# A change to a kernel

A Trainium2 kernel in raw Bass. Each change is traced through the code before it is run; then its result is given, and at the end why.

## The inputs

From the reference program:

~~~python
D_MODEL = 1024
BATCH = 1
SEQ = 512
DEPTH = 2
EPS = 1e-6
NEG_INF = -1e30
FORCED_SCORE = 1e9
NSA_HEADS = 8
NSA_KV_GROUPS = 2
NSA_HEAD_DIM = 64
CMP_BLOCK = 32
CMP_STRIDE = 16
CMP_HIDDEN = 256
SEL_BLOCK = 64
SEL_TOP_N = 16
WINDOW = 512
NSA_Q_BLOCK = 64
MLA_HEADS = 8
MLA_Q_RANK = 256
MLA_KV_RANK = 128
MLA_NOPE_DIM = 64
MLA_ROPE_DIM = 32
MLA_V_DIM = 64
ROPE_THETA = 10000.0
ATTN_Q_BLOCK = 128
REL_BUCKETS = 32
REL_MAX_DIST = 128
CONV_WIDTH = 3
D_FF = 2816
N_EXPERTS = 8
TOP_K = 2
D_FF_EXPERT = 1408
MOE_ROW_BLOCK = 256
NSA_Q_W = NSA_HEADS * NSA_HEAD_DIM
NSA_KV_W = NSA_KV_GROUPS * NSA_HEAD_DIM
NSA_GATE_W = NSA_HEADS * 3
EVEN_IN_SIZES = (NSA_Q_W,) + (NSA_KV_W,) * 6 + (NSA_GATE_W, MLA_Q_RANK, MLA_KV_RANK, MLA_ROPE_DIM)
EVEN_IN_W = sum(EVEN_IN_SIZES)
MIX_OUT_W = NSA_HEADS * NSA_HEAD_DIM + MLA_HEADS * MLA_V_DIM
DEPTH_2 = 1
CHUNK = 64
D_MIX = D_MODEL
LRU_WIDTH = D_MIX // 4
LRU_HEADS = 4
LRU_HEAD_DIM = LRU_WIDTH // LRU_HEADS
CONV_WIDTH_2 = 4
def setup_inputs(seed=0):
    out = dict(first_inputs(seed))
    for name, value in second_inputs(seed + 1).items():
        if name != "x":
            out[name + "_2"] = value
    return out
def setup_inputs(seed=0):
    import zlib
    import numpy as np
    out = dict(_drawn_inputs(seed))
    spreads = {}
    factors = {'nsa_q_norm': 6.854,
     'nsa_k_norm': 3.498,
     'mla_cq_norm': 3.376,
     'mla_ckv_norm': 3.224,
     'mla_q_norm': 4.216,
     'mla_k_norm': 4.639,
     'moe_b_router': 2.858,
     'norm1_g_2': 3.114,
     'lru_ba_2': 64.0,
     'lru_bx_2': 22.343,
     'lru_norm_g_2': 15.873,
     'fox_qnorm_g_2': 7.646,
     'fox_knorm_g_2': 7.891,
     'fox_norm_g_2': 14.781,
     'rwkv_w2_2': 8.0,
     'rwkv_a0_2': 5.802,
     'rwkv_kk_2': 145.45,
     'rwkv_ka_2': 6.065,
     'rwkv_ln_g_2': 33.444,
     'rwkv_ln_b_2': 35.089,
     'norm2_g_2': 3.843,
     'router_gb_2': 36.051,
     'router_eb_2': 37.465,
     'conv_b_2': 2.739}
    for name, (base, spread) in spreads.items():
        noise = np.random.default_rng([zlib.crc32(name.encode()), seed]).standard_normal(out[name].shape)
        drawn = base * np.exp(spread * noise) if base else spread * noise
        out[name] = jnp.asarray(drawn.astype(out[name].dtype))
    for name, factor in factors.items():
        out[name] = (out[name] * factor).astype(out[name].dtype)
    return out
~~~

## The kernel

This version passes the check below. Parts that the changes do not touch are left out, as marked.

~~~python
import math
from contextlib import ExitStack, contextmanager
import numpy as np
import concourse.bass as bass
from concourse import mybir
F32 = mybir.dt.float32
F32R = mybir.dt.float32r
ALU = mybir.AluOpType
ACT = mybir.ActivationFunctionType
AX = mybir.AxisListType
P = 128
SEQ, DM = 512, 1024
NT = SEQ // P
KD = DM // P
# ... lines 15 to 23 left out
class Steps:
    def __init__(self, eng, sem):
        self.eng, self.sem, self.n = eng, sem, 0
# ... lines 27 to 32 left out
def norm_transpose(nc, C, x, gain, xnT, xs, name, loads=None, gain_loaded=None):
# ... lines 34 to 78 left out
        rows = mem.enter_context(nc.sbuf_tensor(name + "_rows", [P, SEQ], F32))
# ... lines 80 to 120 left out
            nc.vector.tensor_copy(rows[0:n, :], PS[0:n, 0, :]).then_inc(s["copied"], 1)
# ... lines 122 to 141 left out
def products(nc, C, name, jobs, ready=None, chained=False, loads=None):
# ... lines 143 to 169 left out
def norm_features(nc, C, name, groups, eps=EPS):
    B = 4
    G = len(groups)
    batches = [range(a, min(a + B, G)) for a in range(0, G, B)]
    with ExitStack() as mem, stage(nc, name, "squared summed logged rstd steps normed") as (block, s):
        sq = mem.enter_context(nc.sbuf_tensor(name + "_sq", [P, 4, SEQ], F32))
        rs = mem.enter_context(nc.sbuf_tensor(name + "_rs", [P, 2 * B, SEQ], F32))
        tt = mem.enter_context(nc.sbuf_tensor(name + "_tt", [P, 2, SEQ], F32))
        ec = mem.enter_context(nc.sbuf_tensor(name + "_eps", [P, 1], F32))
# ... lines 179 to 182 left out
        def part(ap):
# ... lines 184 to 195 left out
                    nc.gpsimd.tensor_tensor(sq[rows, m % 4, 0:n], src, src, ALU.mult).then_inc(s["squared"], 1)
# ... lines 197 to 250 left out
def attention(nc, C, name, jobs, loads=None, beside=None):
# ... lines 252 to 254 left out
    with ExitStack() as mem, stage(
# ... lines 256 to 264 left out
        if loads is not None:
            @block.sync
            def _(sp):
                loads(sp, s) if beside else loads(sp)
        if beside:
            @block.gpsimd
            def _(pool):
                beside.pool(pool, s)
        @block.tensor
# ... lines 274 to 281 stand in the diff
                ins = nc.tensor.matmul(PS[:, u % 3, 0:(i + 1) * P], q[:, i * P:(i + 1) * P], k[:, 0:(i + 1) * P],
                                       start=True, stop=job["extra"] is None)
                if job["extra"] is not None:
                    ins = nc.tensor.matmul(PS[:, u % 3, 0:(i + 1) * P], job["extra"][0], job["extra"][1][:, 0:(i + 1) * P],
                                           start=False, stop=True)
# ... lines 287 to 304 left out
                        nc.tensor.matmul(PS[job["rows"], bank, :], job["first"][0], job["first"][1], start=True, stop=False)
                for kb in range(NT):
                    for n, job in enumerate(both):
                        ins = nc.tensor.matmul(PS[job["rows"], bank, kb * P:SEQ], job["v"](kb), pT[:, (2 * m + n) % 4, kb, kb * P:SEQ],
                                               start=kb == 0 and start and job["first"] is None, stop=kb == NT - 1 and stop)
# ... lines 310 to 362 left out
        def _(dve):
# ... lines 364 to 399 left out
            done = 0
# ... lines 401 to 466 left out
def split_features(nc, C, name, xnT, xL, xH, jobs, plain=(), chained=False, loads=None, wH=None):
    RH = 2
    NP = len(plain)
    with ExitStack() as mem, stage(nc, name, "made taken steps x_high x_split high split") as (block, s):
# ... lines 471 to 513 left out
        def _(dve):
            steps = Steps(dve, s["steps"])
            def low(j):
# ... lines 517 to 520 left out
                nc.vector.tensor_tensor(xL[:, k], xnT[:, k], f32(xH[:, k]), ALU.subtract).then_inc(s["x_split"], 1)
# ... lines 522 to 538 left out
def gated_parts(nc, C, name, xnT, x, parts, F, wg, wu, wd):
    NF = F // P
    ND = 2 * NF
    UR, DR = 4, NF
    last_user = {c % UR: c for c in range(NF)}
    uses = [len(range(r, NF, UR)) for r in range(UR)]
    sems = ("xh xl up_high up_split up_free down_high down_split down_free made u_made silu hidden h_high h_split y_made y_taken "
            + " ".join(f"up{r}" for r in range(UR)) + " " + " ".join(f"down{r}" for r in range(DR)))
    with ExitStack() as mem, stage(nc, name, sems) as (block, s):
        def sb(n, shape, dt=F32R):
            return mem.enter_context(nc.sbuf_tensor(name + n, shape, dt))
# ... lines 550 to 554 left out
        upH, downH, hH, xH = sb("_upH", [P, UR, 2, KD, P]), sb("_downH", [P, DR, 512]), sb("_hH", [P, NF, SEQ]), sb("_xH", [P, KD, SEQ])
# ... lines 556 to 639 left out
        def _(dve):
# ... lines 641 to 645 left out
            with dve.Fori(0, parts) as e:
                def low(tile, whole, high, need, done):
# ... lines 648 to 680 left out
def plan_tiles(nc, mem, name, NC):
    return [mem.enter_context(nc.sbuf_tensor(name + n, shape, dt)) for n, shape, dt in
            (("_table", [P, 17], I32), ("_dests", [P, NC, NT], U32), ("_ids", [P, NT], U32))]
def plan_passes(nc, C, name, tiles, hits, NE, CAP, loads):
# ... lines 685 to 687 left out
    def sb(n, shape, m):
        return m.enter_context(nc.sbuf_tensor(name + n, shape, F32))
    with ExitStack() as m2, stage(nc, name, "zeroed masked counted steps") as (block, s):
        before, mask = sb("_before", [P, P], m2), sb("_mask", [P, NT, NE], m2)
        cnt, t, le, qi = sb("_cnt", [P, NE], m2), sb("_t", [P, 4, NE], m2), sb("_le", [P, Q, NE], m2), sb("_qi", [P, Q], m2)
        tf, place, own, at = sb("_tf", [P, Q], m2), sb("_place", [P, NT, NE], m2), sb("_own", [P, NC, NT, NE], m2), sb("_at", [P, NC, NT], m2)
# ... lines 694 to 749 left out
class ExpertWeights:
    def __init__(self, nc, mem, name, F, wg, wu, wd, NW):
        self.NF, self.NW, self.HK = F // P, NW, KD // 2
        self.chunks = [(f, min(512, F - f)) for f in range(0, F, 512)]
        self.wg, self.wu, self.wd = wg, wu, wd
        self.items = [(m, c, half) for c in range(len(self.chunks)) for m in ("gate", "up") for half in range(2)]
        self.items += [("down", i, min(2, self.NF - i)) for i in range(0, self.NF, 2)]
        self.R, self.AHEAD, self.CUT = 6, 2, 2 if NW else 1
        assert len(self.items) % self.R == 0
        self.w = mem.enter_context(nc.sbuf_tensor(name + "_w", [P, self.R, self.HK * 512], F32))
        self.loaded = [nc.alloc_semaphore(f"{name}_loaded{r}") for r in range(self.R)]
# ... lines 761 to 765 left out
    def columns(self, tile, i, ring, kk):
        flat = tile[:, i % ring, 0:self.size(i)]
# ... lines 768 to 770 left out
    def load(self, sp, e, i):
        kind, c, n = self.items[i]
        flat, come = self.w[:, i % self.R, 0:self.size(i)], self.loaded[i % self.R]
# ... lines 774 to 783 left out
        for j in range(2):
            to = flat[:, j * self.size(i) // 2:(j + 1) * self.size(i) // 2]
# ... lines 786 to 789 left out
def sorted_passes(nc, C, name, x, xnT, ring, table, dests, ids, Q, NE, F, NW, OVER, weight):
# ... lines 791 to 800 left out
    part = F // NW if NW else F
    pieces = [[(max(f, j * part), min(f + n, (j + 1) * part), j) for j in range(max(NW, 1)) if max(f, j * part) < min(f + n, (j + 1) * part)]
              for f, n in chunks]
    NI, S = len(items), 3 if OVER else 4
    after = lambda offset, last=NI - 1: {min(4 * c + offset, last): c for c in range(NC)}
# ... lines 806 to 814 left out
    sems = ("issued sorted idx_come x_come xg_high xg_low xg_over gathered gathered_over high split used free silu hid hid_over "
            "turned turned_over hT_high hT_done hTo_done o_act o_dve o_free stored cw steps " + " ".join(f"got{t}" for t in range(NT)))
    with ExitStack() as mem, stage(nc, name, sems) as (block, s):
        def sb(n, shape, dt=F32R):
            return mem.enter_context(nc.sbuf_tensor(name + n, shape, dt))
# ... lines 820 to 1136 left out
    C = Consts()
    C.PS = mem.enter_context(nc.psum_tensor("PS", [P, 8, 512], F32))
    C.ident = mem.enter_context(nc.sbuf_tensor("ident", [P, P], F32))
    C.ones = mem.enter_context(nc.sbuf_tensor("ones", [P, P], F32))
    C.ones64 = mem.enter_context(nc.sbuf_tensor("ones64", [P, P], F32))
    C.causal = mem.enter_context(nc.sbuf_tensor("causal", [P, P], F32))
    C.one = mem.enter_context(nc.sbuf_tensor("one", [P, 1], F32))
# ... lines 1144 to 1160 left out
NH, HD = 8, 64
# ... lines 1162 to 1179 left out
    half = ROT // 2
# ... lines 1181 to 1187 left out
def mixer_even(nc, C, D, x, xnT):
    with ExitStack() as mem:
        def sb(name, shape, m=mem):
            return m.enter_context(nc.sbuf_tensor("ev_" + name, shape, F32))
        yT = sb("yT", [P, 8, SEQ])
# ... lines 1193 to 1208 left out
        loaded = {n: nc.alloc_semaphore("ev_loaded_" + n) for n in "gx small x tables scratch bias zero w0 w1 w2 w3 w4 cmp mla rope".split()}
        pieces = [(Q0, KC0), (KC0, KS0), (KS0, KW0), (KW0, CQ0), (CQ0, EV_W)]
        with ExitStack() as memB:
# ... lines 1212 to 1217 left out
            with ExitStack() as memW:
                W = sb("W", [P, KD, EV_W], memW)
                WL = low_alias(nc, "ev_W_low", [P, KD, EV_W])
                win = D["ev_w_in"][0].rearrange("(p k) n -> p k n", k=KD)
                small = 0
# ... lines 1223 to 1236 left out
                def load_rest(sp):
                    nonlocal small
                    smalls = [(gcq[:, :], D["mla_cq_norm"][0].rearrange("(k p) -> p k", p=P)),
# ... lines 1240 to 1249 left out
                    small = 16 * len(smalls)
# ... lines 1251 to 1445 left out
        qz = xnT
# ... lines 1447 to 1470 left out
        jobs = []
# ... lines 1472 to 1534 left out
def mixer_odd(nc, C, D, x, xnT):
    TAPS = 3
    with ExitStack() as mem:
        def sb(name, shape, m=mem):
            return m.enter_context(nc.sbuf_tensor("od_" + name, shape, F32))
        yT = sb("yT", [P, 8, SEQ])
        yL = low_alias(nc, "od_yT_low", [P, 8, SEQ])
        gx, taps = sb("gx", [P, KD]), sb("taps", [P, TAPS, 8])
        memW = mem.enter_context(ExitStack())
        cg, cu, conv = sb("cg", [P, SEQ], memW), sb("cu", [P, 2, SEQ + TAPS - 1], memW), sb("conv", [P, 2, SEQ], memW)
        W = sb("W", [P, KD, 3 * DM], memW)
        WL = low_alias(nc, "od_W_low", [P, KD, 3 * DM])
        xH = memW.enter_context(nc.sbuf_tensor("od_xH", [P, KD, SEQ], F32R))
        loaded = {n: nc.alloc_semaphore("od_loaded_" + n) for n in "gx small w0 w1 w2 w3".split()}
        win = D["od_w_in"][0].rearrange("(p k) (s n) -> p k s n", k=KD, s=3)
# ... lines 1550 to 1583 left out
        jobs = []
# ... lines 1585 to 1602 left out
def make_index(nc, name, mem, n):
    index, low = (mem.enter_context(nc.sbuf_tensor(name + s, [P, NT, n], F32)) for s in ("_index", "_low"))
# ... lines 1605 to 1612 left out
def two_of(nc, C, name, mem, scores, n, picked=None):
    def sb(s, shape):
        return mem.enter_context(nc.sbuf_tensor(name + s, shape, F32))
    index, low = make_index(nc, name + "_index", mem, n)
# ... lines 1617 to 1636 left out
def moe_top2(nc, C, D, x, xnT):
    NE, F = D["moe_w_gate"].shape[1], D["moe_w_gate"].shape[3]
# ... lines 1639 to 1641 left out
    with ExitStack() as mem:
        def sb(name, shape, m=mem):
            return m.enter_context(nc.sbuf_tensor("moe_" + name, shape, F32))
        loaded, kept = nc.alloc_semaphore("moe_loaded"), nc.alloc_semaphore("moe_kept")
# ... lines 1646 to 1648 left out
        with ExitStack() as front:
# ... lines 1650 to 1659 left out
            Q = plan_passes(nc, C, "moe_plan", tiles, [one, two], NE, P + 32, lambda sp: sp.wait_ge(kept, 16 * NT))
# ... lines 1661 to 1663 left out
def ffn(nc, C, D, x, xnT):
    with ExitStack() as mem:
        gx = mem.enter_context(nc.sbuf_tensor("ffn_gx", [P, KD], F32))
# ... lines 1667 to 1675 left out
        F = D["ffn_w_gate"].shape[2] // parts
# ... lines 1677 to 1679 left out
def moe_groups(nc, C, D, x, xnT):
    NE, F = D["exp_w_gate_2"].shape[1], D["exp_w_gate_2"].shape[3]
    NG = D["router_gw_2"].shape[2]
# ... lines 1683 to 1685 left out
    with ExitStack() as mem:
        def sb(name, shape, m=mem):
            return m.enter_context(nc.sbuf_tensor("hm_" + name, shape, F32))
        loaded, kept = nc.alloc_semaphore("hm_loaded"), nc.alloc_semaphore("hm_kept")
        ring = ExpertWeights(nc, mem, "hm_pass", PG * F, lambda e, c: gv[e, c], lambda e, c: uv[e, c], lambda e: dv[e], PG)
        tiles = plan_tiles(nc, mem, "hm_plan", 1)
        with ExitStack() as front:
# ... lines 1693 to 1701 left out
            index, low = make_index(nc, "hm_index", front, NG)
# ... lines 1703 to 1736 left out
            Q = plan_passes(nc, C, "hm_plan", tiles, [group], NG, P, weights_kept)
# ... lines 1738 to 1740 left out
LW, FW, RW = 256, 512, 256
XA0, GA0, FQ0, FK0, FV0, FL0, PC0, IN_W = 0, 256, 512, 1024, 1536, 2048, 2056, 2952
CHUNK = 64
SUB = 16
def wkv_masks():
    r, c = np.arange(P)[:, None], np.arange(P)[None, :]
    same = lambda n: (r // n) == (c // n)
    return np.stack([same(SUB) & (r > c), same(SUB) & (r < c), same(2 * SUB) & ~same(SUB) & (r > c),
# ... lines 1749 to 1758 stand in the diff
    XG, FQ, FK, PA, PB = 1, 2, 3, 4, 5
    piece_of = [XG] * 4 + [FQ] * 4 + [FK] * 4 + [PA] * 4 + [PB] * 3
    last_job = {p: NV + max(j for j in range(NJ) if piece_of[j] == p) for p in (XG, FQ, FK)}
    GATE, NORM = 4, 4
    sems = ("made taken x_high x_split high split steps act lam soft conv gated sigm la curve gap root lru squared summed logged rstd newton normed "
            "shifted mixed bent copied decayed placed begun")
    with ExitStack() as mem, stage(nc, "s_in", sems) as (block, s):
        def sb(n, shape, dt=F32):
            return mem.enter_context(nc.sbuf_tensor("s_in_" + n, shape, dt))
# ... lines 1768 to 1774 stand in the diff
                return PA + ORDER[j - 12] // 4, ORDER[j - 12] % 4 * P
            return piece_of[j], (j - piece_of.index(piece_of[j])) * P
        def weights(j):
            p, a = columns(j)
            return W[:, p % 2, :, a:a + P]
        def weights_low(j):
            p, a = columns(j)
            return WL[:, p % 2, :, a:a + P]
# ... lines 1783 to 1846 left out
        def _(act):
# ... lines 1848 to 1852 left out
            def roots(first, n, N):
                for g in range(first, first + n):
                    act.wait_ge(s["summed"], g + 1)
                    if g >= 4:
                        act.wait_ge(s["normed"], g - 3)
                    nc.scalar.activation(rs[:, g % 4], PS[:, NORM + g % 4, :], ACT.Ln, bias=ec[:, 0:1], scale=1.0 / N).then_inc(s["logged"], 1)
                for g in range(first, first + n):
                    act.wait_ge(s["logged"], g + 1)
                    nc.scalar.activation(rs[:, g % 4], rs[:, g % 4], ACT.Exp, scale=-0.5).then_inc(s["rstd"], 1)
# ... lines 1862 to 1864 left out
            for j in range(NJ):
# ... lines 1866 to 1876 left out
                if j == 7:
                    act.wait_ge(s["la"], 2)
                    nc.scalar.activation(flat(h[:, :, :]), flat(la[:, :, :]), ACT.Tanh).then_inc(s["curve"], 1)
                    act.wait_ge(s["curve"], 1)
                    nc.scalar.activation(flat(la[:, :, :]), flat(la[:, :, :]), ACT.Exp).then_inc(s["curve"], 1)
                if j == 8:
                    act.wait_ge(s["gap"], 1)
                    nc.scalar.activation(flat(h[:, :, :]), flat(h[:, :, :]), ACT.Sqrt).then_inc(s["root"], 1)
                    nc.scalar.activation(flat(ga[:, :, :]), flat(ga[:, :, :]), ACT.Gelu_apprx_tanh).then_inc(s["root"], 1)
                if j == 11:
# ... lines 1887 to 1903 stand in the diff
                pool.wait_ge(s["taken"], NV + 4 + g + 1)
# ... lines 1905 to 1929 stand in the diff
            def low(j):
                dve.wait_ge(s["high"], j + 1)
                nc.vector.tensor_tensor(weights_low(j), weights(j), f32(wH[:, j % RH]), ALU.subtract).then_inc(s["split"], 1)
            def x_low(k):
                dve.wait_ge(s["x_high"], k + 1)
                nc.vector.tensor_tensor(xL[:, k], xnT[:, k], f32(xH[:, k]), ALU.subtract).then_inc(s["x_split"], 1)
            def newton(gs, N):
# ... lines 1937 to 1942 left out
                for g in gs:
                    step.n += 1
                    nc.vector.scalar_tensor_tensor(out=tt[:, g % 2], in0=tt[:, g % 2], scalar=-0.5 / N, in1=rs[:, g % 4],
                                                   op0=ALU.mult, op1=ALU.mult).then_inc(s["steps"], 1)
                dve.wait_ge(s["steps"], step.n)
                for g in gs:
                    nc.vector.scalar_tensor_tensor(out=rs[:, g % 4], in0=tt[:, g % 2], scalar=1.5, in1=rs[:, g % 4],
                                                   op0=ALU.add, op1=ALU.mult).then_inc(s["newton"], 1)
                dve.wait_ge(s["newton"], gs[-1] + 1)
            def normed(gs):
# ... lines 1953 to 1960 stand in the diff
                for k in range(1, 4):
                    ins = nc.vector.scalar_tensor_tensor(out=xc[:, i], in0=xa[:, i, k:k + SEQ], scalar=taps[:, k, i:i + 1],
                                                         in1=xc[:, i], op0=ALU.mult, op1=ALU.add)
                    if k < 3:
                        step(ins)
# ... lines 1966 to 1971 stand in the diff
            for t in range(NT):
                dve.wait_ge(s["made"], t + 1)
                nc.vector.tensor_copy(fv[:, t], PS[:, t, :]).then_inc(s["taken"], 1)
            dve.wait_ge(s["made"], NV)
            nc.vector.tensor_copy(fl[:, :], PS[0:8, 0, :]).then_inc(s["taken"], 1)
            for k in range(2):
                x_low(k)
            low(0)
# ... lines 1980 to 1987 left out
                nc.vector.tensor_copy(features[j], PS[:, n % NF, :]).then_inc(s["taken"], 1)
# ... lines 1989 to 2042 left out
def mixer_second(nc, C, D, x, xnT):
    with ExitStack() as mem:
        def sb(name, shape, m=mem):
            return m.enter_context(nc.sbuf_tensor("s_" + name, shape, F32))
        yT = sb("yT", [P, 8, SEQ])
        yL = low_alias(nc, "s_yT_low", [P, 8, SEQ])
        pm = sb("pm", [P, 7, SEQ + 1])
        cols = {}
        for n, w in (("gx", KD), ("lng", 2), ("cb", 2), ("ba", 2), ("bx", 2), ("lam", 2), ("fqg", 1), ("fkg", 1), ("fng", 4),
                     ("mu", 7), ("w0", 2), ("a0", 2), ("kk", 2), ("ka", 2), ("rk", 2), ("rlg", 2), ("rlb", 2), ("fb", 1)):
            cols[n] = sb(n, [P, w])
        taps = sb("taps", [P, 4, 2])
        wa, wx = sb("wa", [P, 2, P]), sb("wx", [P, 2, P])
        low = sb("low", [P, 3, RW])
        loaded = {n: nc.alloc_semaphore("s_loaded_" + n) for n in "gx small wfl w0 w1 w2 w3 w4 w5 wkv".split()}
# ... lines 2058 to 2064 stand in the diff
        smalls += [(cols["fkg"][a:a + HD, :], column(D["fox_knorm_g_2"][0])) for a in (0, HD)]
        smalls += [(cols["fb"][0:8, :], column(D["fox_fb_2"][0])), (cols["lam"][:, :], tiles("lru_lambda_2")), (cols["cb"][:, :], tiles("conv_b_2"))]
        smalls += [(taps[:, i], D["conv_w_2"][0, i].rearrange("(j p) -> p j", p=P)) for i in range(4)]
        for a in (0, HD):
            for i in range(2):
                smalls += [(wa[a:a + HD, i, a:a + HD], D["lru_wa_2"][0, 2 * i + a // HD]),
                           (wx[a:a + HD, i, a:a + HD], D["lru_wx_2"][0, 2 * i + a // HD])]
        smalls += [(cols[c][:, :], tiles(n)) for c, n in (
# ... lines 2073 to 2076 left out
        small = 16 * len(smalls)
        with ExitStack() as memW:
            xa, ga, fl = sb("xa", [P, 2, SEQ + 3], memW), sb("ga", [P, 2, SEQ], memW), sb("fl", [8, SEQ], memW)
            wfl, W = sb("wfl", [P, KD, 8], memW), sb("W", [P, 2, KD, 512], memW)
            WL = low_alias(nc, "s_W_low", [P, 2, KD, 512])
            with stage(nc, "s_load", "x") as (block, s):
# ... lines 2083 to 2086 left out
                def _(dve):
                    nc.vector.memset(wa[:, :, :], 0.0)
                    nc.vector.memset(wx[:, :, :], 0.0)
                    nc.vector.memset(xa[:, :, 0:3], 0.0)
                    nc.vector.memset(pm[:, :, 0:1], 0.0)
            def first_pieces(sp):
                for i in (0, 1):
                    a, b = pieces[i]
                    sp.dma_start(W[:, i], win[:, :, a:b]).then_inc(loaded[f"w{i}"], 16)
                    if i == 0:
                        sp.dma_start(wfl[:, :, :], win[:, :, FL0:FL0 + 8]).then_inc(loaded["wfl"], 16)
# ... lines 2098 to 2117 stand in the diff
        spare = [t[:, :, :].rearrange("p t (h c) -> p t h c", h=4) for t in (fq, fk, fk_even, fv)]
        rwkv(nc, C, D, yT, xnT, pm, cols, prep, spare, At, Bt, Kt, Rt, al, gl, bonus, eLx, enL, eL, masks)
        memF.close()
        wout = sb("wout", [P, 8, DM])
        woutL = low_alias(nc, "s_wout_low", [P, 8, DM])
        add_projection(nc, C, "s_out", yT, yL, wout, woutL, x, D["w_out_2"][0].rearrange("(k p) n -> p k n", p=P))
        nc.clear_and_free_semaphores(list(loaded.values()))
        nc.all_engine_barrier(sem_only=True)
def paired(nc, C, name, jobs, first=None):
    with stage(nc, name, "made taken steps") as (block, s):
        PS = C.PS
        @block.tensor
        def _(pe):
            for n, (after, items, take) in enumerate(jobs):
# ... lines 2132 to 2140 left out
                ins.then_inc(s["made"], 1)
        @block.vector
        def _(dve):
            steps = Steps(dve, s["steps"])
            if first is not None:
                first(dve, steps)
            for n, (after, items, take) in enumerate(jobs):
                dve.wait_ge(s["made"], n + 1)
# ... lines 2149 to 2158 stand in the diff
    def flat(self, tile):
        return tile[:, :, :].rearrange("p a b -> p (a b)")
    def sync(self, sp, s, masks, D):
        sp.dma_start(masks[:, :, :], D["wkv_masks"].rearrange("m p c -> p m c")).then_inc(self.loaded, 16)
        sp.dma_start(self.restart[:, :], D["chunk_restart"]).then_inc(self.loaded, 16)
    def pool(self, pool, s):
        g, p, flat = self.nc.gpsimd, self.p, self.flat
# ... lines 2166 to 2189 stand in the diff
        done(g.tensor_tensor(self.al[:, :, :], self.al[:, :, :], p[:, 2:4], ALU.mult), "keyed", 1)
        pool.wait_ge(s["grown"], 3)
        g.tensor_tensor(self.Rt[:, :, :], p[:, 0:2], self.eL[:, :, :], ALU.mult)
        g.tensor_tensor(flat(self.Bt), flat(self.Bt), flat(self.enL), ALU.mult)
        g.tensor_tensor(flat(self.Kt), flat(self.al), flat(self.enL), ALU.mult)
        for m in range(4):
            pool.wait_ge(s["stored"], m + 1)
            if m == 1:
                pool.wait_ge(s["bonused"], 2)
            if m == 3:
                pool.wait_ge(s["normsum"], 1)
            g.tensor_tensor(self.squares[m], self.yT[:, 2 + m], self.yT[:, 2 + m], ALU.mult).then_inc(s["squared"], 1)
    def tensor(self, pe, s, u):
        t, PS, p, low, C = self.nc.tensor, self.C.PS, self.p, self.low, self.C
        if u == 0:
            for bank, i, part, rows in ((5, 0, 0, slice(0, 32)), (6, 1, 0, slice(0, 32)), (7, 0, 1, slice(32, 64)), (4, 1, 1, slice(32, 64))):
                t.matmul(PS[:, bank, :], low[rows, part, i * P:(i + 1) * P], p[rows, 6], start=True, stop=True).then_inc(s["first_low"], 1)
        if u == 2:
            pe.wait_ge(s["gates"], 2)
            for i in range(2):
                t.matmul(PS[:, 5 + i, :], low[HD:P, 2, i * P:(i + 1) * P], p[HD:P, 6], start=True, stop=True).then_inc(s["opened"], 1)
        if u == 3:
            pe.wait_ge(s["gates"], 4)
        if u == 6:
            pe.wait_ge(s["glc"], 2)
            pe.wait_ge(s["kk"], 3)
            for i in range(2):
# ... lines 2217 to 2229 stand in the diff
                ins = t.matmul(PS[:, 7, :], C.ones[:, :], self.squares[m], start=m == 0, stop=False)
            ins.then_inc(s["normsum"], 1)
    def tensor_end(self, pe, s):
        for m in (2, 3):
            pe.wait_ge(s["squared"], m + 1)
            ins = self.nc.tensor.matmul(self.C.PS[:, 7, :], self.C.ones[:, :], self.squares[m], start=False, stop=m == 3)
        ins.then_inc(s["normsum"], 1)
    def scalar(self, act, s, u):
        a, PS, flat, cols = self.nc.scalar, self.C.PS, self.flat, self.cols
        if u == 1:
            for n, (bank, dst, i, b) in enumerate(((5, self.enL, 0, "w0"), (6, self.enL, 1, "w0"), (7, self.al, 0, "a0"), (4, self.al, 1, "a0"))):
                act.wait_ge(s["first_low"], n + 1)
# ... lines 2242 to 2251 left out
        if u == 13:
            act.wait_ge(s["grown"], 2)
            a.activation(flat(self.eL), flat(self.eL), ACT.Exp).then_inc(s["grown"], 1)
    def scalar_end(self, act, s):
        act.wait_ge(s["normsum"], 2)
        act.wait_ge(s["unit"], 1)
        self.nc.scalar.activation(self.rs[:, 0], self.C.PS[:, 7, :], ACT.Ln, bias=self.ec[:, 0:1], scale=1.0 / FW).then_inc(s["nlog"], 1)
        act.wait_ge(s["nlog"], 1)
        self.nc.scalar.activation(self.rs[:, 0], self.rs[:, 0], ACT.Exp, scale=-0.5).then_inc(s["nroot"], 1)
    def vector(self, dve, s, u):
        v, PS, flat, cols, p = self.nc.vector, self.C.PS, self.flat, self.cols, self.p
        At, al, bonus = self.At, self.al, self.bonus
# ... lines 2264 to 2273 stand in the diff
        if u == 3:
            dve.wait_ge(s["gates"], 2)
            v.tensor_scalar(flat(self.enL), flat(self.enL), -math.exp(-0.5), None, ALU.mult).then_inc(s["steps_d"], 1)
        if u == 4:
            for i in range(2):
                dve.wait_ge(s["opened"], i + 1)
                v.tensor_copy(self.gl[:, i], PS[:, 5 + i, :]).then_inc(s["glc"], 1)
        if u in (5, 6):
            dve.wait_ge(s["steps_d"], 2)
            dve.wait_ge(self.loaded, 32)
            v.tensor_tensor_scan(self.eL[:, u - 5], self.restart[:, :], self.enL[:, u - 5], 0.0, ALU.mult, ALU.add).then_inc(s["cum"], 1)
# ... lines 2285 to 2310 stand in the diff
        dve.wait_ge(s["nroot"], 1)
        self.nc.vector.scalar_tensor_tensor(out=self.rs[:, 1], in0=self.C.PS[:, 7, :], scalar=FW * EPS, in1=self.rs[:, 0], op0=ALU.add, op1=ALU.mult)
    def finish_norm(self, dve, step):
        v, y, t = self.nc.vector, self.rs[:, 0], self.rs[:, 1]
        step(v.scalar_tensor_tensor(out=t, in0=t, scalar=-0.5 / FW, in1=y, op0=ALU.mult, op1=ALU.mult))
        step(v.scalar_tensor_tensor(out=y, in0=t, scalar=1.5, in1=y, op0=ALU.add, op1=ALU.mult))
        for m in range(4):
            v.scalar_tensor_tensor(out=self.yT[:, 2 + m], in0=self.yT[:, 2 + m], scalar=self.cols["fng"][:, m:m + 1], in1=y,
                                   op0=ALU.mult, op1=ALU.mult)
def rwkv(nc, C, D, yT, xnT, pm, cols, prep, spare, At, Bt, Kt, Rt, al, gl, bonus, eLx, enL, eL, masks):
    PR, HH = 2, 4
    with ExitStack() as mem:
        def sb(name, shape, m=mem):
            return m.enter_context(nc.sbuf_tensor("rw_" + name, shape, F32))
        p = pm[:, :, 1:]
        with ExitStack() as m:
# ... lines 2327 to 2337 left out
            S = sb("S", [P, 9, PR, HD], m)
# ... lines 2339 to 2387 left out
            def level(make):
                done = len(jobs)
# ... lines 2390 to 2396 left out
            done = len(jobs)
# ... lines 2398 to 2413 left out
            done = len(jobs)
# ... lines 2415 to 2461 left out
            done = len(jobs)
# ... lines 2463 to 2491 left out
def two_blocks(nc, D, out):
    stored = nc.alloc_semaphore("out_stored")
    with ExitStack() as mem:
        x = mem.enter_context(nc.sbuf_tensor("x", [P, NT, DM], F32))
        xnT = mem.enter_context(nc.sbuf_tensor("xnT", [P, KD, SEQ], F32))
        xL = low_alias(nc, "xnT_low", [P, KD, SEQ])
        C = make_consts(nc, mem)
        C.xL = xL
# ... lines 2500 to 2502 left out
        C.slots = {n: dram(n + "_slots", [a, 1], U32) for n, a in most.items()}
        C.made_rows = {n: dram(n + "_made", [a, DM]) for n, a in most.items()}
        C.token_rows = {n: dram(n + "_tokens", [SEQ, DM]) for n in most}
        C.token_weights = dram("hm_pass_token_weights", [SEQ, 4])
# ... lines 2507 to 2521 left out
    arrays, D = {}, {}
    for name, a in list(inputs.items()) + [(n, f()) for n, f in CONSTANTS.items()]:
        arrays[f"in_{name}"] = np.ascontiguousarray(a)
        D[name] = nc.dram_tensor(f"in_{name}", arrays[f"in_{name}"].shape, F32, kind="ExternalInput").ap()
# ... lines 2526 to 2529 left out
~~~

## The check

Each version is built for the chip and then run in the instruction-level simulator with its race detector on. The run must end, and the outputs must be finite and agree with the reference within bounds. A version can fail by a data race, a semaphore race, a deadlock, NaN or inf, wrong values, a read of memory that it has not written, or a refusal by the build. The simulator fills memory that was never written with NaN and refuses most reads of bytes that still belong to an earlier tile.

## Change 1, to the kernel above

~~~diff
--- before.py
+++ after.py
@@ -274,8 +274,6 @@
         def _(pe):
             def scores(u):
                 job, i = jobs[u // NT], u % NT
-                if beside and i == 0:
-                    pe.wait_ge(s["queried"], u // NT + 1)
                 if u >= 3:
                     pe.wait_ge(s["exped"], u - 2)
                 q, k = job["q"], job["k"]
@@ -1749,10 +1747,10 @@
                      same(CHUNK) & ~same(2 * SUB) & (r > c), same(CHUNK) & (r < c), same(CHUNK) & (r <= c)]).astype(np.float32)
 def chunk_restart():
     return np.broadcast_to((np.arange(SEQ) % CHUNK != 0).astype(np.float32), (P, SEQ)).copy()
-def second_inputs(nc, C, D, xnT, xH, win, W, WL, wfl, loaded, pieces, small, smalls, cols, taps, wa, wx, xa, ga, fq, fk, fk_even, fv, fl, pm, yT, decay):
+def second_inputs(nc, C, D, xnT, xH, win, W, WL, wfl, loaded, pieces, small, smalls, cols, taps, wa, wx, xa, ga, fq, fq_even, fk, fk_even, fv, fl, pm, yT, decay):
     xL, PS = C.xL, C.PS
     RH, NF, NV = 3, 4, NT + 1
-    ORDER = (6, 2, 3, 0, 1, 4, 5)
+    ORDER = (2, 3, 0, 1, 6, 4, 5)
     features = ([xa[:, i, 3:] for i in range(2)] + [ga[:, i] for i in range(2)] + [fq[:, i] for i in range(4)]
                 + [fk[:, i] for i in range(4)] + [pm[:, i, 1:] for i in ORDER])
     NJ = len(features)
@@ -1768,7 +1766,7 @@
         wH = sb("wH", [P, RH, KD, P], F32R)
         xc, r, i_, la, h = (sb(n, [P, 2, SEQ]) for n in ("xc", "r", "i", "la", "h"))
         lc, lf, ones_row = sb("lc", [P, 6, 2]), sb("lf", [8, SEQ]), sb("one_row", [8, SEQ])
-        sq, rs, tt, ec = sb("sq", [P, 4, SEQ]), sb("rs", [P, 4, SEQ]), sb("tt", [P, 2, SEQ]), sb("eps", [P, 1])
+        sq, rs, tt, ec = sb("sq", [P, 4, SEQ]), sb("rs", [P, 4, SEQ]), xa[:, :, 0:SEQ], sb("eps", [P, 1])
         flat = lambda ap: ap.rearrange("p a b -> p (a b)")
         def columns(j):
             if j >= 12:
@@ -1887,17 +1885,19 @@
                     roots(0, 4, HD)
                 if j == 15:
                     roots(4, 4, HD)
-                if j == 16:
-                    act.wait_ge(s["mixed"], 1)
+                if j == 17:
+                    roots(8, 1, LW)
+                if j == 18:
+                    act.wait_ge(s["mixed"], 5)
                     nc.scalar.activation(pm[0:32, 6, 1:], pm[0:32, 6, 1:], ACT.Tanh)
                     nc.scalar.activation(pm[HD:P, 6, 1:], pm[HD:P, 6, 1:], ACT.Sigmoid)
-                if j == 18:
-                    roots(8, 1, LW)
         @block.gpsimd
         def _(pool):
             begin = Steps(pool, s["begun"])
             begin(nc.gpsimd.memset(ec[:, :], EPS))
-            begin(nc.gpsimd.memset(fk_even[HD:P], 0.0))
+            nc.gpsimd.memset(fk_even[HD:P], 0.0)
+            begin(nc.gpsimd.memset(fq_even[HD:P], 0.0))
+            begin(nc.gpsimd.memset(fq_even[HD:HD + 1], 1.0))
             nc.gpsimd.memset(ones_row[:, :], 1.0).then_inc(s["squared"], 1)
             pool.wait_ge(s["squared"], 1)
             for g, (t, i, gain) in enumerate(normal):
@@ -1905,25 +1905,16 @@
                 if g >= 4:
                     pool.wait_ge(s["summed"], g - 3)
                 nc.gpsimd.tensor_tensor(sq[:, g % 4], t[:, i], t[:, i], ALU.mult).then_inc(s["squared"], 1)
-            def shift(m):
-                i = ORDER[m]
-                pool.wait_ge(s["taken"], NV + 12 + m + 1)
-                if m >= 2:
-                    pool.wait_ge(s["mixed"], m - 1)
-                nc.gpsimd.tensor_tensor(r[:, m % 2], pm[:, i, 0:SEQ], pm[:, i, 1:], ALU.subtract).then_inc(s["shifted"], 1)
-            shift(0)
+            pool.wait_ge(s["normed"], 4)
+            begin(nc.gpsimd.memset(fq[0:HD], 0.0))
+            begin(nc.gpsimd.memset(fq[0:1], 1.0))
             for half in range(2):
                 pool.wait_ge(s["lru"], half + 1)
                 pool.wait_ge(s["summed"], 5 + half)
                 nc.gpsimd.tensor_tensor(sq[:, half], ga[:, half], ga[:, half], ALU.mult).then_inc(s["squared"], 1)
-            shift(1)
-            pool.wait_ge(s["shifted"], 2)
             for i in range(4):
                 pool.wait_ge(s["normed"], 5 + i)
                 nc.gpsimd.tensor_copy(fk_even[0:HD, i], fk[0:HD, i]).then_inc(s["copied"], 1)
-            pool.wait_ge(s["copied"], 4)
-            for m in range(2, 6):
-                shift(m)
         @block.vector
         def _(dve):
             step = Steps(dve, s["steps"])
@@ -1953,8 +1944,14 @@
                 newton(gs, HD)
                 for g in gs:
                     t, i, gain = normal[g]
-                    nc.vector.scalar_tensor_tensor(out=t[:, i], in0=t[:, i], scalar=gain[:, 0:1], in1=rs[:, g % 4],
-                                                   op0=ALU.mult, op1=ALU.mult).then_inc(s["normed"], 1)
+                    if g < 4:
+                        for half, to in ((slice(0, HD), fq_even), (slice(HD, P), fq)):
+                            ins = nc.vector.scalar_tensor_tensor(out=to[half, i], in0=fq[half, i], scalar=gain[half, 0:1],
+                                                                 in1=rs[half, g % 4], op0=ALU.mult, op1=ALU.mult)
+                        ins.then_inc(s["normed"], 1)
+                    else:
+                        nc.vector.scalar_tensor_tensor(out=t[:, i], in0=t[:, i], scalar=gain[:, 0:1], in1=rs[:, g % 4],
+                                                       op0=ALU.mult, op1=ALU.mult).then_inc(s["normed"], 1)
                 dve.wait_ge(s["normed"], gs[-1] + 1)
             def conv(i):
                 step(nc.vector.tensor_scalar(xc[:, i], xa[:, i, 0:SEQ], taps[:, 0, i:i + 1], cols["cb"][:, i:i + 1], ALU.mult, ALU.add))
@@ -1966,6 +1963,8 @@
                 ins.then_inc(s["conv"], 1)
             def mix(m):
                 i = ORDER[m]
+                dve.wait_ge(s["taken"], NV + 12 + m + 1)
+                nc.vector.tensor_tensor(r[:, m % 2], pm[:, i, 0:SEQ], pm[:, i, 1:], ALU.subtract).then_inc(s["shifted"], 1)
                 dve.wait_ge(s["shifted"], m + 1)
                 nc.vector.scalar_tensor_tensor(out=pm[:, i, 1:], in0=r[:, m % 2], scalar=cols["mu"][:, i:i + 1], in1=pm[:, i, 1:],
                                                op0=ALU.mult, op1=ALU.add).then_inc(s["mixed"], 1)
@@ -2058,7 +2057,7 @@
         pieces = [(FV0, FL0), (XA0, FQ0), (FQ0, FK0), (FK0, FV0), (PC0, PC0 + 512), (PC0 + 512, IN_W)]
         memF = ExitStack()
         fq, fk, fv = sb("fq", [P, 4, SEQ], memF), sb("fk", [P, 4, SEQ], memF), sb("fv", [P, NT, SEQ], memF)
-        fk_even, decay = sb("fk_even", [P, 4, SEQ], memF), sb("decay", [8, SEQ], memF)
+        fk_even, fq_even, decay = sb("fk_even", [P, 4, SEQ], memF), sb("fq_even", [P, 4, SEQ], memF), sb("decay", [8, SEQ], memF)
         win = D["w_in_2"][0].rearrange("(p k) n -> p k n", k=KD)
         tiles = lambda n: D[n][0].rearrange("(i p) -> p i", p=P)
         smalls = [(cols["fqg"][a:a + HD, :], column(D["fox_qnorm_g_2"][0])) for a in (0, HD)]
@@ -2098,20 +2097,19 @@
             norm_transpose(nc, C, x, cols["gx"], xnT, yT[:, :, :].rearrange("p (t a) b -> p t (a b)", a=2), "s_norm",
                            first_pieces, (loaded["gx"], 16))
             second_inputs(nc, C, D, xnT, yL, win, W, WL, wfl, loaded, pieces, small, smalls, cols, taps, wa, wx, xa, ga,
-                          fq, fk, fk_even, fv, fl, pm, yT, decay)
+                          fq, fq_even, fk, fk_even, fv, fl, pm, yT, decay)
         At, Bt, Kt, Rt, al, gl, bonus, rs, eLx, enL, eL = (
             memF.enter_context(nc.sbuf_tensor("rw_" + n, [P, 2, SEQ], F32)) for n in
             ("At", "Bt", "Kt", "Rt", "al", "gl", "bonus", "rs", "eLx", "enL", "eL"))
         masks, ocol, ec = sb("rw_masks", [P, 6, P], memF), sb("rw_ocol", [P, 2], memF), sb("rw_eps", [P, 1], memF)
-        qz = xnT
         with ExitStack() as m:
             restart, shift = sb("restart", [P, SEQ], m), sb("shift", [P, SEQ], m)
-            prep = ThirdBranch(nc, C, pm, cols, low, fq, qz, yT, At, Bt, Kt, Rt, al, gl, bonus, rs, eLx, enL, eL, restart, ocol, ec, shift,
+            prep = ThirdBranch(nc, C, pm, cols, low, yT, At, Bt, Kt, Rt, al, gl, bonus, rs, eLx, enL, eL, restart, ocol, ec, shift,
                                loaded["wkv"])
             jobs = []
             for h in range(8):
                 half = slice(h % 2 * HD, h % 2 * HD + HD)
-                jobs.append(dict(q=qz[:, h], k=(fk_even, fk)[h % 2][:, h // 2], v=lambda kb, h=h: fv[:, kb, h * HD:(h + 1) * HD],
+                jobs.append(dict(q=(fq_even, fq)[h % 2][:, h // 2], k=(fk_even, fk)[h % 2][:, h // 2], v=lambda kb, h=h: fv[:, kb, h * HD:(h + 1) * HD],
                                  bias=C.causal[:, :], extra=None, gate=None, first=None, start=True, stop=True,
                                  rows=half, bank=h // 2 % 2, out=yT[:, 2 + h // 2]))
             attention(nc, C, "s_fox", jobs, lambda sp, s: prep.sync(sp, s, masks, D), prep)
@@ -2149,10 +2147,10 @@
                 take(PS[:, 2 * (n % 4):2 * (n % 4) + 2, :], steps).then_inc(s["taken"], 1)
                 dve.wait_ge(s["taken"], n + 1)
 class ThirdBranch:
-    sems = "queried shifted mixed kk first_low gates opened summed_low glc rooted cum past grown rows unit scaled_b affine keyed bonused bonus_sum bonus_done steps_d steps_a steps_p squared normsum nlog nroot"
-    def __init__(self, nc, C, pm, cols, low, fq, qz, yT, At, Bt, Kt, Rt, al, gl, bonus, rs, eLx, enL, eL, restart, ocol, ec, shift, loaded):
+    sems = "shifted mixed kk first_low gates opened summed_low glc rooted cum past grown unit scaled_b affine keyed bonused bonus_sum bonus_done steps_d steps_a steps_p squared normsum nlog nroot"
+    def __init__(self, nc, C, pm, cols, low, yT, At, Bt, Kt, Rt, al, gl, bonus, rs, eLx, enL, eL, restart, ocol, ec, shift, loaded):
         self.nc, self.C, self.pm, self.p, self.cols, self.low = nc, C, pm, pm[:, :, 1:], cols, low
-        self.fq, self.qz, self.yT = fq, qz, yT
+        self.yT = yT
         self.At, self.Bt, self.Kt, self.Rt, self.al, self.gl, self.bonus, self.rs = At, Bt, Kt, Rt, al, gl, bonus, rs
         self.eLx, self.enL, self.eL, self.restart, self.ocol, self.ec, self.shift, self.loaded = eLx, enL, eL, restart, ocol, ec, shift, loaded
         self.squares = [self.p[:, 6], self.p[:, 2], self.p[:, 3], self.p[:, 6]]
@@ -2166,24 +2164,10 @@
         def done(ins, name, n):
             ins.then_inc(s[name], 1)
             pool.wait_ge(s[name], n)
-        def query(h):
-            m, own = h // 2, slice(h % 2 * HD, h % 2 * HD + HD)
-            other, row = slice((1 - h % 2) * HD, (2 - h % 2) * HD), (1 - h % 2) * HD
-            done(g.memset(self.qz[other, h], 0.0), "rows", 2 * h + 1)
-            done(g.tensor_copy(self.qz[own, h], self.fq[own, m]), "rows", 2 * h + 2)
-            done(g.memset(self.qz[row:row + 1, h], 1.0), "queried", h + 1)
-        query(0)
-        query(1)
-        done(g.tensor_tensor(self.shift[:, :], self.pm[:, 5, 0:SEQ], p[:, 5], ALU.subtract), "shifted", 1)
-        query(2)
         pool.wait_ge(s["kk"], 2)
         done(g.tensor_tensor(flat(self.bonus), flat(self.At), flat(self.At), ALU.mult), "kk", 3)
-        for h in range(3, 6):
-            query(h)
         pool.wait_ge(s["cum"], 2)
         done(g.tensor_tensor(flat(self.eLx), flat(self.eL), flat(self.enL), ALU.subtract), "past", 1)
-        query(6)
-        query(7)
         pool.wait_ge(s["unit"], 1)
         done(g.tensor_tensor(flat(self.Bt), flat(self.At), flat(self.al), ALU.mult), "scaled_b", 1)
         pool.wait_ge(s["affine"], 2)
@@ -2217,13 +2201,13 @@
                 t.matmul(PS[:, 5 + i, :], C.ones64[:, :], self.bonus[:, i], start=True, stop=True).then_inc(s["summed_low"], 1)
         if u == 10:
             pe.wait_ge(s["rooted"], 2)
-        if u in (20, 23):
-            i = (u - 20) // 3
+        if u in (23, 26):
+            i = (u - 23) // 3
             pe.wait_ge(s["bonused"], i + 1)
             if i:
                 pe.wait_ge(s["bonus_done"], 1)
             t.matmul(PS[:, 7, :], C.ones64[:, :], self.bonus[:, i], start=True, stop=True).then_inc(s["bonus_sum"], 1)
-        if u == 27:
+        if u == 30:
             pe.wait_ge(s["bonus_done"], 2)
             for m in range(2):
                 pe.wait_ge(s["squared"], m + 1)
@@ -2264,10 +2248,12 @@
         if u == 0:
             v.memset(self.ec[:, :], EPS)
             v.tensor_scalar(self.ocol[:, :], cols["ka"][:, :], -1.0, 1.0, ALU.mult, ALU.add).then_inc(s["steps_d"], 1)
+        if u == 2:
+            v.tensor_tensor(self.shift[:, :], self.pm[:, 5, 0:SEQ], p[:, 5], ALU.subtract).then_inc(s["shifted"], 1)
         if u == 1:
             for i in range(2):
                 v.tensor_scalar(At[:, i], p[:, 2 + i], cols["kk"][:, i:i + 1], None, ALU.mult).then_inc(s["kk"], 1)
-        if u == 2:
+        if u == 3:
             dve.wait_ge(s["shifted"], 1)
             v.scalar_tensor_tensor(out=p[:, 5], in0=self.shift[:, :], scalar=cols["mu"][:, 5:6], in1=p[:, 5],
                                    op0=ALU.mult, op1=ALU.add).then_inc(s["mixed"], 1)
@@ -2285,26 +2271,27 @@
         if u == 9:
             dve.wait_ge(s["rooted"], 2)
             v.tensor_scalar(flat(self.rs), flat(self.rs), 1e-12, None, ALU.max).then_inc(s["steps_d"], 1)
-        if u == 10:
+        if u in (10, 11, 12, 13):
             dve.wait_ge(s["steps_d"], 3)
-            v.reciprocal(flat(self.rs), flat(self.rs)).then_inc(s["steps_d"], 1)
-        if u == 11:
-            dve.wait_ge(s["steps_d"], 4)
+            part = self.rs[:, (u - 10) // 2, (u - 10) % 2 * 256:(u - 10) % 2 * 256 + 256]
+            v.reciprocal(part, part).then_inc(s["steps_d"], 1)
+        if u == 14:
+            dve.wait_ge(s["steps_d"], 7)
             v.tensor_tensor(flat(At), flat(At), flat(self.rs), ALU.mult).then_inc(s["unit"], 1)
-        if u == 14:
+        if u == 17:
             dve.wait_ge(s["scaled_b"], 1)
             for i in range(2):
                 v.tensor_scalar(al[:, i], al[:, i], cols["ka"][:, i:i + 1], self.ocol[:, i:i + 1], ALU.mult, ALU.add).then_inc(s["affine"], 1)
-        if u == 15:
+        if u == 18:
             dve.wait_ge(s["grown"], 1)
             v.scalar_tensor_tensor(out=flat(At), in0=flat(At), scalar=-1.0, in1=flat(self.eLx), op0=ALU.mult, op1=ALU.mult)
-        if u in (17, 18):
-            i = u - 17
+        if u in (20, 21):
+            i = u - 20
             dve.wait_ge(s["keyed"], 1)
             v.scalar_tensor_tensor(out=bonus[:, i], in0=al[:, i], scalar=cols["rk"][:, i:i + 1], in1=p[:, i],
                                    op0=ALU.mult, op1=ALU.mult).then_inc(s["bonused"], 1)
-        if u in (21, 24):
-            i = (u - 21) // 3
+        if u in (24, 27):
+            i = (u - 24) // 3
             dve.wait_ge(s["bonus_sum"], i + 1)
             v.tensor_tensor(bonus[:, i], PS[:, 7, :], p[:, 4 + i], ALU.mult).then_inc(s["bonus_done"], 1)
     def vector_end(self, dve, s):
~~~

### Trace

1. Hunks in order.
- `attention`: the PE wait on `queried` is removed.
- `second_inputs`: new parameter `fq_even`; `ORDER` becomes (2,3,0,1,6,4,5).
- `tt` becomes `xa[:, :, 0:SEQ]`.
- ACT: `roots(8,1,LW)` moves from j 18 to 17; Tanh/Sigmoid move from j 16 (`mixed` 1) to j 18 (`mixed` 5).
- Pool: memsets of `fq_even`, later of `fq[0:HD]` and `fq[0:1]`; the shifts go.
- DVE: `normed` writes two halves for g<4; `mix` does its own subtraction.
- `mixer_second`: allocates `fq_even` (8192 B per partition); jobs take q from `fq_even`/`fq`.
- `ThirdBranch`: `queried`, `rows` and `query` go; the shift moves to DVE u=2; the reciprocal is cut in four; later steps move by three units.

2. Space in `second_inputs`, bytes per partition. x, xnT and yT take 49152; printed constants 2052; pm 7·513·4 = 14364; cols 46·4 = 184; taps 32; wa and wx 2048; low 3072. That is 70904. Five `fq`-sized tiles add 40960 and decay 2048: 113912. xa 4120, ga 4096, fl 2048, wfl 256, W 32768: 157200. wH 12288, five tiles 20480, lc 48, lf and one_row 4096, sq and rs 16384, eps 4: 210500. Usable SBUF on trn2 is about 208 KiB by the Trainium skill's page on SBUF, so the visible sum leaves about 2,300 B. A separate `tt` (4096) would not have fitted. Constants on lines 1144 to 1160 are not shown; the visible sum fits.

3. Space in attention. The 113912 plus eleven rw tiles 45056, masks 3072, restart and shift 4096 gives 166136. `pT` is indexed as 4 x 4 x 512 and so likely 32768: 198904. The rest of attention's tiles and those of `rwkv` are not all shown, so no total can be formed there.

4. Does `tt` overwrite `xa` while `conv` still needs it? Newton's writes of `tt` need `rstd`, which ACT raises in roots from j==11 on. ACT earlier executed `act.wait_ge(s["la"], 2)` at j==7, and la comes from gates fed by `xc`, the output of `conv`. `xa` is a DVE input of `conv` only in the printed lines. The slice keeps shape [P,2,SEQ], so `tt[:, g % 2]` is a legal [P,512] view. Closed by the `la` wait.

5. Who writes each byte of the new q? Even heads: DVE writes `fq_even[0:HD]` for i=0..3; Pool writes rows 64..127 zero, then row 64 to 1.0, with `begin` waiting in between. The removed `query(h)` for even h put own rows at 0:64 and the one at row 64: the same. Odd heads: rows 64..127 are scaled in place in `fq`, rows 0..63 zero, row 0 one. That again matches `query`. Head h uses tile h//2 in both forms.

6. Can Pool zero `fq[0:HD]` while the DVE still reads it? The first-half instruction has no increment; only the second carries `.then_inc(s["normed"], 1)`. The VectorE queue is strict FIFO, and the increment of the second fires after it; the first is ahead of it in the pipe. Pool issues the memset after `pool.wait_ge(s["normed"], 4)`, i.e. after g=3's second half. Pool's own squares of `fq` precede it, and `normed` depends on `summed` of those squares.

7. Operand legality of the halves: in0 `fq[64:128]`, in1 `rs[64:128]`, gain `[64:128]`, out start 64. All start in one quadrant, so the two-quadrant hazard does not arise. Pool memsets touch SBUF only.

8. `memset(fk_even[HD:P])` lost its `begin`. The following `fq_even[HD:P]` memset uses the same partitions and cores; each core takes it after its share of the first, so its completion covers both. Later writers of row HD of `fk_even` stand on unseen lines.

9. `ORDER`. Jobs 12..15 take 2,3,0,1, all in piece PA+0 = 4; jobs 16..18 take 6,4,5 in piece 5. This now agrees with `piece_of`. `mix(0..5)` covers {2,3,0,1,6,4}, the same set as before, and index 5 remains for `ThirdBranch`. The weight-arrival waits are on left-out lines.

10. `mix`. Trip m=0 waits `taken` NV+13 and writes r[:,0]; m=2 reuses r[:,0] after `mix(0)` on the same engine, where each subtraction is followed by a wait on `shifted` m+1. The last, m=5, waits NV+18 and `shifted` 6. Pool formerly waited for the same `taken` before `shifted`, so a self-wait on a later take would have hung earlier too.

11. ACT. At j=18 `mixed` 5 is `mix(4)`, i=6, so Tanh and Sigmoid act on the mixed feature 6. Roots(8) at j=17 needs `summed` 9, hence `lru` 2, and Pool's new `normed` 4, which comes from roots at j==11. No cycle shows in those lines. The PE place of that sum, and whether `high` is raised ahead in the iteration, are left out.

12. Attention start. Without `queried`, scores(0) reads `fq_even` written in the previous stage, just as `fk_even` is read. The pool and DVE writes complete before that stage ends, and the shared `stage` separates them. Dropped names `rows`, `queried`, `self.fq` and `self.qz` have no printed user left; the constructor's arguments match in order.

13. Counts in `ThirdBranch`. `steps_d`: u0 → 1, u3 → 2, u9 → 3; u 10..13 → 4..7 over rs halves (0,0),(0,256),(1,0),(1,256); u14 waits 7. Shift: DVE u2 increments `shifted`, u3 waits 1. `kk`: 2 from DVE, 3 from Pool, unchanged.

14. Chain with offsets. `unit` at u14, Pool `scaled_b`, u17 `affine`, Pool `keyed`, u20 and 21 `bonused`; PE 23 waits 1; DVE 24 `bonus_done` 1; PE 26; DVE 27; PE 30 waits `bonus_done` 2. The distances PE−DVE are 3, 2 and 3 as before, and 30 is below 32 units. At u=24 a new pair begins; would DVE need output from PE beyond 26 first? Those lines are left out. Bank 7 use stays serial: the sum at 26 waits `bonus_done` 1, the norm sum at 30 waits 2. `tensor_end` then waits `squared` 3 and 4; Pool's m==3 needs `normsum` 1, raised at u=30 before it.

15. No fault is found. The riskiest new access is Pool's zeroing of `fq[0:HD]`, closed by `pool.wait_ge(s["normed"], 4)`. The residual risks are the tight margin of about 2,300 B and a hang from moved waits against unseen loop positions. The forecast is a pass.

Verdict before the run: it passes the check (chance of passing: 77 in 100).

### Result

The version passed the check. It also gave the right result on a Trainium2 chip.

## Why change 1 passed

A near version failed with a data race:

~~~text
RaceCondition: Single-core race (core 0)
WRITE(xnT) without proper synchronization with prior op READ(xnT_low_49) which is PE instruction #7442, but this WRITE is only synchronized with PE instructions through #7441.
Prior Instruction I-10364 :  PE Matmult wait:S[s_in_x_split]>=1 out=[dt.float32@PS_set+512:[[4096, 128], [1, 512]]] in=[dt.float32r@xnT_low_49_set:[[4096, 128], [1, 512]], dt.float32r@s_in_wH_set:[[3072, 128], [1, 128]]] start_tensor_calc=True stop_tensor_calc=False tile_size=(128, 128) tile_position=(0, 0) 
Current Instruction I-11035 :  PL Memset wait:S[s_in_x_split]>=8 out=[dt.float32@xnT_set+262144:[[4096, 64], [1, 512]]] mode=Const constant=0 
~~~

From that version to this one (the hunks that bear on the fault; 3 others are left out):

~~~diff
--- before.py
+++ after.py
@@ -1892,20 +1892,13 @@
                     nc.scalar.activation(pm[0:32, 6, 1:], pm[0:32, 6, 1:], ACT.Tanh)
                     nc.scalar.activation(pm[HD:P, 6, 1:], pm[HD:P, 6, 1:], ACT.Sigmoid)
-        qz = xnT
         @block.gpsimd
         def _(pool):
             begin = Steps(pool, s["begun"])
             begin(nc.gpsimd.memset(ec[:, :], EPS))
-            begin(nc.gpsimd.memset(fk_even[HD:P], 0.0))
+            nc.gpsimd.memset(fk_even[HD:P], 0.0)
+            begin(nc.gpsimd.memset(fq_even[HD:P], 0.0))
+            begin(nc.gpsimd.memset(fq_even[HD:HD + 1], 1.0))
             nc.gpsimd.memset(ones_row[:, :], 1.0).then_inc(s["squared"], 1)
             pool.wait_ge(s["squared"], 1)
-            pool.wait_ge(s["made"], NV)
-            pool.wait_ge(s["x_split"], KD)
-            for a in range(8):
-                other = slice((1 - a % 2) * HD, (2 - a % 2) * HD)
-                ins = nc.gpsimd.memset(qz[other, a], 0.0)
-            begin(ins)
-            begin(nc.gpsimd.memset(qz[HD:HD + 1, 0:8:2], 1.0))
-            begin(nc.gpsimd.memset(qz[0:1, 1:8:2], 1.0))
             for g, (t, i, gain) in enumerate(normal):
                 pool.wait_ge(s["taken"], NV + 4 + g + 1)
@@ -1913,4 +1906,7 @@
                     pool.wait_ge(s["summed"], g - 3)
                 nc.gpsimd.tensor_tensor(sq[:, g % 4], t[:, i], t[:, i], ALU.mult).then_inc(s["squared"], 1)
+            pool.wait_ge(s["normed"], 4)
+            begin(nc.gpsimd.memset(fq[0:HD], 0.0))
+            begin(nc.gpsimd.memset(fq[0:1], 1.0))
             for half in range(2):
                 pool.wait_ge(s["lru"], half + 1)
@@ -1950,7 +1946,6 @@
                     t, i, gain = normal[g]
                     if g < 4:
-                        for a in (0, 1):
-                            half = slice(a * HD, a * HD + HD)
-                            ins = nc.vector.scalar_tensor_tensor(out=qz[half, 2 * i + a], in0=t[half, i], scalar=gain[half, 0:1],
+                        for half, to in ((slice(0, HD), fq_even), (slice(HD, P), fq)):
+                            ins = nc.vector.scalar_tensor_tensor(out=to[half, i], in0=fq[half, i], scalar=gain[half, 0:1],
                                                                  in1=rs[half, g % 4], op0=ALU.mult, op1=ALU.mult)
                         ins.then_inc(s["normed"], 1)
@@ -2063,5 +2058,5 @@
         memF = ExitStack()
         fq, fk, fv = sb("fq", [P, 4, SEQ], memF), sb("fk", [P, 4, SEQ], memF), sb("fv", [P, NT, SEQ], memF)
-        fk_even, decay = sb("fk_even", [P, 4, SEQ], memF), sb("decay", [8, SEQ], memF)
+        fk_even, fq_even, decay = sb("fk_even", [P, 4, SEQ], memF), sb("fq_even", [P, 4, SEQ], memF), sb("decay", [8, SEQ], memF)
         win = D["w_in_2"][0].rearrange("(p k) n -> p k n", k=KD)
         tiles = lambda n: D[n][0].rearrange("(i p) -> p i", p=P)
@@ -2103,10 +2098,9 @@
                            first_pieces, (loaded["gx"], 16))
             second_inputs(nc, C, D, xnT, yL, win, W, WL, wfl, loaded, pieces, small, smalls, cols, taps, wa, wx, xa, ga,
-                          fq, fk, fk_even, fv, fl, pm, yT, decay)
+                          fq, fq_even, fk, fk_even, fv, fl, pm, yT, decay)
         At, Bt, Kt, Rt, al, gl, bonus, rs, eLx, enL, eL = (
             memF.enter_context(nc.sbuf_tensor("rw_" + n, [P, 2, SEQ], F32)) for n in
             ("At", "Bt", "Kt", "Rt", "al", "gl", "bonus", "rs", "eLx", "enL", "eL"))
         masks, ocol, ec = sb("rw_masks", [P, 6, P], memF), sb("rw_ocol", [P, 2], memF), sb("rw_eps", [P, 1], memF)
-        qz = xnT
         with ExitStack() as m:
             restart, shift = sb("restart", [P, SEQ], m), sb("shift", [P, SEQ], m)
@@ -2116,5 +2110,5 @@
             for h in range(8):
                 half = slice(h % 2 * HD, h % 2 * HD + HD)
-                jobs.append(dict(q=qz[:, h], k=(fk_even, fk)[h % 2][:, h // 2], v=lambda kb, h=h: fv[:, kb, h * HD:(h + 1) * HD],
+                jobs.append(dict(q=(fq_even, fq)[h % 2][:, h // 2], k=(fk_even, fk)[h % 2][:, h // 2], v=lambda kb, h=h: fv[:, kb, h * HD:(h + 1) * HD],
                                  bias=C.causal[:, :], extra=None, gate=None, first=None, start=True, stop=True,
                                  rows=half, bank=h // 2 % 2, out=yT[:, 2 + h // 2]))
~~~

The delicate point is writing q before the attention stage. Here it goes to `fq_even` and in place to `fq`, which no printed PE line of this stage reads. Pool zeroes `fq[0:HD]` only after `pool.wait_ge(s["normed"], 4)`. That count comes from the DVE's second-half write for g=3, queued behind every read of those rows; Pool's own squares come before it.

The near version used `qz = xnT`. Its Pool memset waited for `made` NV and `x_split` KD (8). The first says the five products before the features are done, the second that the DVE has made all low parts. Neither says that PE has finished reading x. The message names the pair: the memset at `xnT_set+262144` (4096 x 64, so partition 64, slot 0) against PE matmul #7442 on `xnT_low_49`, with PE ordered only through #7441. Its output offset 512 is bank 1, which fits job NV = 5 with NF = 4, likely the first feature product.

The deleted Pool memsets of `qz`, the one named in the message among them, together with the new tile and `for half, to in (...)`, remove every printed q write to xnT in this stage. The deciding rule, a write needs synchronization covering every earlier reader of the bytes, comes from the message. In the kernel before the change, Pool filled `qz` in the attention stage, after this one.

The trace in hindsight. The forecast was right. Steps 5 and 6 decided it: each row of q has its writer, and the zeroing of `fq[0:HD]` waits for `normed` 4, after the last reader. The trace never says why xnT was unsafe as an early destination, but the bytes it does follow are those now written.

The sums recount: 210500 bytes, about 2,300 left, `steps_d` 7 at u 14, `mixed` 5 for feature 6.

The `pT` size in step 3 is a guess. Steps 4, 9, 11, 12 and 14 lean partly on left-out lines: the gates, weight arrival, the PE place of the sum, `stage`, and attention's pairing. The build and run settle the space doubt and the possible hang from the moved waits.

To carry over. When a fill of a reused buffer moves into an earlier stage, list every engine still reading those bytes, aliases such as `xnT_low` included, and check that the wait covers the last reader rather than the producer's progress.
